# A change to a kernel

A Trainium2 kernel in Tile. Each change is traced through the code before it is run; then its result is given, and at the end why.

## The inputs

From the reference program:

~~~python
D_MODEL = 1024
BATCH = 1
SEQ = 1024
DEPTH = 1
PLE_DIM = 256
BRANCH_WIDTH = D_MODEL // 2
N_BRANCH = 3
FOX_HEAD_DIM = 64
FOX_HEADS = BRANCH_WIDTH // FOX_HEAD_DIM
FOX_WIDTH = FOX_HEADS * FOX_HEAD_DIM
FOX_BLOCK = 128
SC_WIDTH = BRANCH_WIDTH
SC_KERNEL = 3
DN_HEAD_DIM = 128
DN_HEADS = BRANCH_WIDTH // DN_HEAD_DIM
DN_WIDTH = DN_HEADS * DN_HEAD_DIM
DN_CONV = 4
DN_CHUNK = 64
D_FF = 128 * ((8 * D_MODEL // 3 + 127) // 128)
FFN_CONV = 3
EPS = 1e-6
IN_SIZES = (3 * FOX_WIDTH, FOX_HEADS, 3 * SC_WIDTH, 3 * DN_WIDTH, DN_HEADS, DN_HEADS, DN_WIDTH, N_BRANCH * D_MODEL)
IN_WIDTH = sum(IN_SIZES)
kernel_name = 'hybrid_fox_shortconv_gdn_parallel_block'
~~~

The reference program's inputs, by name, type and shape:

~~~text
x: float32 [1, 1024, 1024]
p: float32 [1, 1, 1024, 256]
g_mix: float32 [1, 1024]
w_in: float32 [1, 1024, 8208]
b_fox_f: float32 [1, 8]
fox_q_gain: float32 [1, 64]
fox_k_gain: float32 [1, 64]
sc_conv_w: float32 [1, 3, 512]
dn_conv_w: float32 [1, 4, 1536]
dn_a_log: float32 [1, 4]
dn_dt_bias: float32 [1, 4]
dn_norm_gain: float32 [1, 128]
w_branch: float32 [1, 3, 512, 1024]
w_o: float32 [1, 1024, 1024]
g_ffn: float32 [1, 1024]
w_up: float32 [1, 1024, 5632]
ffn_conv_w: float32 [1, 3, 5632]
w_down: float32 [1, 2816, 1024]
g_ple: float32 [1, 1024]
w_ple_gate: float32 [1, 1024, 1024]
w_ple: float32 [1, 256, 1024]
~~~

## The kernel

This version passes the check below. Parts that the changes do not touch are left out, as marked.

~~~python
from contextlib import ExitStack, contextmanager
import concourse.bass as bass
import concourse.tile as tile
from concourse import mybir
from concourse._compat import with_exitstack
F32 = mybir.dt.float32
F32R = mybir.dt.float32r
AF = mybir.ActivationFunctionType
ALU = mybir.AluOpType
AX = mybir.AxisListType
P = 128
T = 1024
D = 1024
KT = D // P
NF = 22
EPS = 1e-6
BIG = 1e30
LOG2E = 1.4426950408889634
LN2_HI, LN2_LO = 0.693145751953125, 1.4286068203094172e-6
ROUND = 1.5 * 2**23
# ... lines 21 to 26 stand in the diff
        "fox": [["", "", "", "s"],
                ["k", "gs", "", ""],
                ["", "", "", ""],
                ["", "v", "", ""],
                ["ks", "", "k", "k"],
                ["", "", "g", ""],
                ["", "", "", "s"],
                ["v", "s", "g", ""]]}
NB = (slice(0, 512), slice(512, 1024))
C_G1, C_G2, C_G3, C_QG, C_KG, C_SC, C_DN, C_NG, C_FF = 0, 8, 16, 24, 25, 26, 38, 86, 87
NCOL = C_FF + 132
U_FQ, U_FK, U_FV, U_SB, U_SC, U_SV, U_DN, U_Z, U_GT = 0, 4, 8, 12, 16, 20, 24, 36, 40
@with_exitstack
def hybrid_block(ctx: ExitStack, tc: tile.TileContext, I, out, dbg=None):
    nc = tc.nc
    dbg = dbg or {}
    V, S, G, Q = nc.vector, nc.scalar, nc.gpsimd, nc.sync
    uid = [0]
    def nm(s):
        uid[0] += 1
        return f"{s}_{uid[0]}"
    cp = ctx.enter_context(tc.tile_pool(name="cp", bufs=1))
    wp = ctx.enter_context(tc.tile_pool(name="wp", bufs=2))
    xp = ctx.enter_context(tc.tile_pool(name="xp", bufs=16))
    dr = ctx.enter_context(tc.tile_pool(name="dr", bufs=1, space=bass.MemoryType.DRAM))
    scopes, homes = [], {}
    @contextmanager
    def phase(name, psum=None, **roles):
        with ExitStack() as es:
            def pool(n, **k):
                return es.enter_context(tc.tile_pool(name=n, bufs=1, reuse_waits="tile", **k))
            sb = pool(name)
            ps = pool(name + "p", space=bass.MemoryType.PSUM) if psum else None
            old = dict(homes)
            homes.update({r: (sb, n) for r, n in roles.items()})
            homes.update({r: (ps, n) for r, n in (psum or {}).items()})
            scopes.append(sb)
            yield
            scopes.pop()
            homes.clear()
            homes.update(old)
    def pt(tag, bufs, w=512, dt=F32):
        pool, n = homes.setdefault(tag, (scopes[-1], bufs))
        return pool.tile([P, w], dt, tag=tag, name=nm(tag), bufs=n)
    def bank(role):
        pool, n = homes[role]
        return pool.tile([P, 512], F32, tag=role, name=nm(role), bufs=n)
    def mmb():
        return bank("mm")
    def smb():
        return bank("sm")
    def evb():
        return bank("ev")
    def tmp(role="tmp", dt=F32, w=512):
        return pt(role if role in homes else "tmp", 0, 516, dt)[:, 0:w]
    def small(n):
        return cp.tile([P, 8], F32, tag="small", name=nm("small"), bufs=24)[:, 0:n]
    def const(shape, dt, name):
        return cp.tile(shape, dt, tag=name, name=name)
    S.preload_act_table_set("natural_log_exp_and_others")
    cst = const([P, 7, P], F32, "cst")
    cols = const([P, NCOL], F32, "cols")
    rows = const([P, 16], F32, "rows")
    Q.dma_start(cols, I["cols"])
    ident, Uf, maskI, maskS, caus, bdf, off32 = (cst[:, i, :] for i in range(7))
    ones_r = const([P, P], F32R, "ones_r")
# ... lines 93 to 114 stand in the diff
            for j in range(kts):
                h, l = mov[j]
                wh, wl = w[(koff + j) // 4]
                sl = slice((koff + j) % 4 * P, (koff + j) % 4 * P + P)
                mm(ps, wh[:, sl], h[:, NB[nb]], j == 0, False)
# ... lines 120 to 125 stand in the diff
        if t is None:
            t = tmp("t") if w == 512 else small(w)
        S.activation(t, ps, AF.Ln, scale=scale)
        S.activation(y, t, AF.Exp, scale=-0.5)
        S.activation(t, y, AF.Square)
        V.scalar_tensor_tensor(out=t, in0=t, scalar=(0.5 if neg else -0.5) * scale, in1=ps, op0=ALU.mult, op1=ALU.mult)
        return t, y
    def newton(o, t, y, neg=False):
        V.scalar_tensor_tensor(out=o, in0=t, scalar=-1.5 if neg else 1.5, in1=y, op0=ALU.add, op1=ALU.mult)
    def norm_operand(kt, x, c):
        h, l = (xp.tile([P, T], F32R, tag="xg", name=nm("xg")) for _ in range(2))
        for nb in range(2):
            S.activation(h[:, NB[nb]], x[:, NB[nb]], AF.Copy, scale=col(c + kt))
            V.scalar_tensor_tensor(out=l[:, NB[nb]], in0=x[:, NB[nb]], scalar=col(c + kt),
                                   in1=h.bitcast(F32)[:, NB[nb]], op0=ALU.mult, op1=ALU.subtract)
        return h, l
    def sumsq(acc, x, first, eng=(G, G)):
        for nb in range(2):
            if first:
                S.activation(acc[nb], x[:, NB[nb]], AF.Square)
            else:
                sq = tmp("sq")
                S.activation(sq, x[:, NB[nb]], AF.Square)
                eng[nb].tensor_tensor(out=acc[nb], in0=acc[nb], in1=sq, op=ALU.add)
    def make_rstd(acc):
        r = cp.tile([P, T], F32, tag="rs", name=nm("rs"))
        for nb in range(2):
            h, l = tmp("h", F32R), tmp("l", F32R)
            S.activation(h, acc[nb], AF.Copy)
            V.scalar_tensor_tensor(out=l, in0=acc[nb], scalar=D * EPS / P, in1=h.bitcast(F32),
                                   op0=ALU.add, op1=ALU.subtract)
            ps = smb()
            mm(ps, ones_r, h, True, False)
            mm(ps, ones_r, l, False, True)
            newton(r[:, NB[nb]], *rsqrt(ps, 1.0 / D))
        return r
    ydr = [[dr.tile([P, T], F32, tag=f"y{b}{j}", name=f"y{b}{j}") for j in range(4)] for b in range(3)]
    ydn = dr.tile([P, 4, T], F32, tag="ydn", name="ydn")
    qdr = dr.tile([P, 4, T], F32, tag="qdr", name="qdr")
    kdr = dr.tile([P, 4, T], F32, tag="kdr", name="kdr")
# ... lines 166 to 171 stand in the diff
                                          ("beta", "eG", "eGt", "kdx", "nbe", "ssqq"))
    bd_r = const([P, P], F32R, "bd_r")
    U_r = const([P, P], F32R, "U_r")
    early = {}
    def first_norm():
        ones_f = pt("ones_f", 1, P)
        V.memset(ones_f, 1.0)
        V.tensor_copy(ones_r, ones_f)
        wsr, wsp = pt("wsr", 1, P), pt("wsp", 1, 256, F32R)
        pair = wsp.rearrange("p (k t c) -> p k t c", t=2, c=16)
        Q.dma_start(wsr, I["wsm"])
        S.activation(pair[:, :, 0], wsr.rearrange("p (k c) -> p k c", c=16), AF.Copy)
        V.tensor_tensor(out=pair[:, :, 1], in0=wsr.rearrange("p (k c) -> p k c", c=16),
                        in1=pair[:, :, 0].bitcast(F32), op=ALU.subtract)
        acc = [pt("acc", 2) for _ in range(2)]
        xr, xg = [pt("xr", 8, T) for _ in range(KT)], []
        for kt in range(KT):
            Q.dma_start(xr[kt], I["xT"][kt])
            xg.append(norm_operand(kt, xr[kt], C_G1))
            if kt == 1:
                early[U_FQ] = wload(I["win"][U_FQ])
        Q.dma_start(cst, I["cst"])
        Q.dma_start(rows, I["rows"])
# ... lines 195 to 197 left out
        for nb in range(2):
            for kt in range(KT):
                h, l = xg[kt]
                for n, x in ((32, h), (16, l)) if kt == 0 else ((16, l), (32, h)):
                    mm(few[nb][:n], wsp[:, kt * 32 : kt * 32 + n], x[:, NB[nb]], kt == 0 and n == 32,
                       kt == KT - 1 and n == 32)
        for kt in range(KT):
            sumsq(acc, xr[kt], kt == 0, (V, G))
        return xg, make_rstd(acc), few
    def exp32(x):
        n, r, k = (pt(t, 1, x.shape[-1]) for t in ("en", "er", "Yz"))
        k = k.bitcast(mybir.dt.int32)
        V.tensor_scalar(out=x, in0=x, scalar1=87.0, scalar2=-87.0, op0=ALU.min, op1=ALU.max)
        V.tensor_scalar(out=n, in0=x, scalar1=LOG2E, scalar2=ROUND, op0=ALU.mult, op1=ALU.add)
        V.tensor_scalar(out=n, in0=n, scalar1=-ROUND, scalar2=None, op0=ALU.add)
        V.tensor_scalar(out=k, in0=n, scalar1=127.0, scalar2=None, op0=ALU.add)
        V.tensor_scalar(out=k, in0=k, scalar1=23, scalar2=None, op0=ALU.logical_shift_left)
        V.scalar_tensor_tensor(out=r, in0=n, scalar=-LN2_HI, in1=x, op0=ALU.mult, op1=ALU.add)
        V.scalar_tensor_tensor(out=r, in0=n, scalar=-LN2_LO, in1=r, op0=ALU.mult, op1=ALU.add)
        V.tensor_scalar(out=x, in0=r, scalar1=1.0 / 5040, scalar2=None, op0=ALU.mult)
        for c in (720, 120, 24, 6, 2, 1):
            V.scalar_tensor_tensor(out=x, in0=x, scalar=1.0 / c, in1=r, op0=ALU.add, op1=ALU.mult)
        V.scalar_tensor_tensor(out=x, in0=x, scalar=1.0, in1=k.bitcast(F32), op0=ALU.add, op1=ALU.mult)
    def few_logits(few):
        sm32 = pt("sm32", 1, T)
        for nb, ps in enumerate(few):
            V.tensor_tensor(out=sm32[:32, NB[nb]], in0=ps[:32], in1=rs[:32, NB[nb]], op=ALU.mult)
# ... lines 225 to 230 left out
        V.tensor_tensor(out=smt, in0=smt, in1=both[:, :, 1], op=ALU.add)
        return smt
    def scalars(smt):
# ... lines 234 to 241 left out
        V.scalar_tensor_tensor(out=Y[:, :, 0:8], in0=smt[:, :, 0:8], scalar=-1.0,
                               in1=rows[:, 0:8].unsqueeze(1).to_broadcast([P, 8, 8]),
                               op0=ALU.mult, op1=ALU.subtract)
        V.tensor_tensor(out=Y[:, :, 8:12], in0=smt[:, :, 12:16],
                        in1=rows[:, 8:12].unsqueeze(1).to_broadcast([P, 8, 4]), op=ALU.add)
        V.scalar_tensor_tensor(out=Ye, in0=Y, scalar=-1.0, in1=Y, op0=ALU.mult, op1=ALU.min)
# ... lines 248 to 251 left out
        V.tensor_scalar(out=z, in0=e, scalar1=2.0, scalar2=None, op0=ALU.add)
        V.reciprocal(z, z)
        V.scalar_tensor_tensor(out=z, in0=z, scalar=2.0, in1=e, op0=ALU.mult, op1=ALU.mult)
        V.scalar_tensor_tensor(out=q, in0=z, scalar=0.25, in1=z, op0=ALU.mult, op1=ALU.mult)
        V.tensor_scalar(out=a, in0=q, scalar1=1.0 / 17, scalar2=None, op0=ALU.mult)
        for c in (15, 13, 11, 9, 7, 5, 3):
            V.scalar_tensor_tensor(out=a, in0=a, scalar=1.0 / c, in1=q, op0=ALU.add, op1=ALU.mult)
        V.scalar_tensor_tensor(out=a, in0=a, scalar=1.0, in1=z, op0=ALU.add, op1=ALU.mult)
        V.scalar_tensor_tensor(out=y[:, 0:96], in0=y[:, 0:96], scalar=0.0, in1=a, op0=ALU.max, op1=ALU.add)
        lf = flat("er")
        V.tensor_scalar(out=byc(lf)[:, 0:8, :], in0=Y[:, :, 0:8].rearrange("p t c -> p c t"), scalar1=-1.0,
                        scalar2=None, op0=ALU.mult)
        V.scalar_tensor_tensor(out=byc(lf)[:, 8:12, :], in0=Y[:, :, 8:12].rearrange("p t c -> p c t"), scalar=-1.0,
                               in1=ye[:, 96:100].unsqueeze(2).to_broadcast([P, 4, 8]), op0=ALU.mult, op1=ALU.mult)
        lfh, lfl = (pt(n, 1, 96, F32R) for n in ("lfh", "lfl"))
        split(lfh, lfl, lf[:, 0:96])
        V.tensor_scalar(out=beta, in0=smt[:, :, 8:12].rearrange("p t c -> p c t"), scalar1=-80.0, scalar2=None,
                        op0=ALU.max)
        S.activation(beta, beta, AF.Exp, scale=-1.0)
        S.activation(beta, beta, AF.Ln, bias=1.0)
        S.activation(beta, beta, AF.Exp, scale=-1.0)
        ptot, pg = smb(), smb()
        for m, o in ((ones_r, ptot), (U_r, pg)):
            mm(o[:, 0:96], m, lfh, True, False)
            mm(o[:, 0:96], m, lfl, False, True)
# ... lines 277 to 279 left out
        for t in range(7):
            V.tensor_tensor(out=cpre[:, 0:8, t + 1], in0=cpre[:, 0:8, t], in1=tot[:, 0:8, t], op=ALU.add)
        V.tensor_tensor(out=gall, in0=pg[:, 0:96].rearrange("p (c t) -> p c t", t=8), in1=cpre, op=ALU.add)
# ... lines 283 to 286 left out
        Q.dma_start(cdr.rearrange("c (t i) -> (c t) i", i=P), gt[:96])
        S.activation(eG, Gc, AF.Exp)
        S.activation(eGt, tot[:, 8:12, :], AF.Exp)
        V.tensor_tensor(out=kdx, in0=tot[:, 8:12, :], in1=Gc, op=ALU.subtract)
        S.activation(kdx, kdx, AF.Exp)
        V.scalar_tensor_tensor(out=nbe, in0=eG, scalar=-1.0, in1=beta, op0=ALU.mult, op1=ALU.mult)
    def sq_sum(x, m, eps, q):
        h, l = tmp("h", F32R), tmp("l", F32R)
        S.activation(h, x, AF.Square)
        G.tensor_tensor(out=q, in0=x, in1=x, op=ALU.mult)
        V.scalar_tensor_tensor(out=l, in0=q, scalar=eps, in1=h.bitcast(F32), op0=ALU.add, op1=ALU.subtract)
        ps = evb()
        mm(ps, m, h, True, False)
        mm(ps, m, l, False, True)
        return ps
    def conv_in(nb, prev, k):
        cv = tmp("cv", w=516)
        if nb == 0:
            G.memset(cv[:, 0 : k - 1], 0.0)
        else:
            G.tensor_copy(cv[:, 0 : k - 1], prev[:, 512 : 512 + k - 1])
        return cv
    def conv_out(cv, c0, k):
        o = tmp("o")
        S.activation(o, cv[:, 0:512], AF.Copy, scale=col(c0))
        for i in range(1, k):
            V.scalar_tensor_tensor(out=o, in0=cv[:, i : i + 512], scalar=col(c0 + i), in1=o,
                                   op0=ALU.mult, op1=ALU.add)
        return o
    def short_conv(j):
        hold = {}
        def ev_sc(nb, ps):
            t = pt("sc", 3)
            V.tensor_tensor(out=t, in0=ps, in1=rs[:, NB[nb]], op=ALU.mult)
            hold["c", nb] = t
        def ev_sv(nb, ps):
            cv = conv_in(nb, hold.get(("cv", 0)), 3)
            hold["cv", nb] = cv
            t = cv[:, 2:514]
            V.tensor_tensor(out=t, in0=ps, in1=rs[:, NB[nb]], op=ALU.mult)
            G.tensor_tensor(out=t, in0=t, in1=hold["c", nb], op=ALU.mult)
            o = conv_out(cv, C_SC + 3 * j, 3)
            y = hold["c", nb]
            G.tensor_tensor(out=y, in0=o, in1=rs[:, NB[nb]], op=ALU.mult)
            hold["y", nb] = y
        def ev_sb(nb, ps):
            y = hold["y", nb]
            V.tensor_tensor(out=y, in0=ps, in1=y, op=ALU.mult)
            Q.dma_start(ydr[1][j][:, NB[nb]], y)
        def run(kind):
            u, f = {"c": (U_SC, ev_sc), "v": (U_SV, ev_sv), "b": (U_SB, ev_sb)}[kind]
            dense(wload(I["win"][u + j]), KT, xg, f)
        return run
    def fox_proj(j):
        def st():
            return pt("st", 10, T, F32R)
        qs, kh, kl, vs = [], [], [], []
        def evac_qk(isq):
            def f(nb, ps):
                s = NB[nb]
                u = tmp("o")
                V.tensor_tensor(out=u, in0=ps, in1=rs[:, s], op=ALU.mult)
                q = tmp("sg")
                t, y = rsqrt(sq_sum(u, bd_r, EPS, q), 1.0 if isq else 1.0 / 64, neg=isq, t=q)
                G.tensor_tensor(out=u, in0=u, in1=y, op=ALU.mult)
                newton(u, t, u, neg=isq)
                g = col(C_QG if isq else C_KG)
                def low(o, i, hi):
                    V.scalar_tensor_tensor(out=o, in0=u[i], scalar=g[i], in1=hi.bitcast(F32)[i, s],
                                           op0=ALU.mult, op1=ALU.subtract)
                for e in range(2):
                    a, b = slice(64 * e, 64 * e + 64), slice(64 - 64 * e, 128 - 64 * e)
                    if isq:
                        S.activation(qs[e][a, s], u[a], AF.Copy, scale=g[a])
                        low(qs[e][b, s], a, qs[e])
                    else:
                        S.activation(kh[e][a, s], u[a], AF.Copy, scale=g[a])
                        S.activation(kh[e][b, s], u[a], AF.Copy, scale=g[a])
                        low(kl[e][a, s], a, kh[e])
                        S.activation(kl[e][b, s], kl[e].bitcast(F32)[a, s], AF.Copy)
# ... lines 367 to 390 left out
        for nb in range(2):
# ... lines 392 to 394 left out
    def softmax(e, b, cb, cd, qs, kh, kl, vs):
        pr = []
        for s in range(2):
            qt = 2 * b + s
            n = (qt + 1) * P
            sp, mn, sm = [], small(4), small(4)
# ... lines 401 to 432 left out
    def weigh(j, e, b, pr, vs):
        a, b_ = slice(64 * e, 64 * e + 64), slice(64 - 64 * e, 128 - 64 * e)
        py = bank("py")
        def values(i, w, h, l):
            last = i == b
# ... lines 438 to 460 left out
        V.tensor_tensor(out=yt[a, 0:256], in0=py[a, 0:256], in1=yt[a, 256:512], op=ALU.add)
# ... lines 462 to 473 left out
    gdr = {}
    def sigmoid(o):
        sg = tmp("sg")
        V.tensor_scalar(out=sg, in0=o, scalar1=-80.0, scalar2=None, op0=ALU.max)
        S.activation(sg, sg, AF.Exp, scale=-1.0)
        S.activation(sg, sg, AF.Ln, bias=1.0)
        S.activation(sg, sg, AF.Exp, scale=-1.0)
        return sg
    def silu(o):
        sg = sigmoid(o)
        G.tensor_tensor(out=o, in0=o, in1=sg, op=ALU.mult)
        return sg
    def gate_tile(b, dt):
# ... lines 487 to 490 left out
        gdr[b, dt] = dr.tile([P, T], F32, tag=f"g{b}{dt}", name=f"g{b}{dt}")
# ... lines 492 to 499 left out
    def dn_tile(kind, h):
        hold = {}
        ki = "qkv".index(kind)
        def f(nb, ps):
            cv = conv_in(nb, hold.get(0), 4)
# ... lines 505 to 507 left out
            sg = silu(o)
# ... lines 509 to 520 left out
        S.activation(e, e, AF.Exp, scale=sign)
        return gb, e
    def dn_solve():
        A, TT = (pt(n, 1, 4096).rearrange("p (x j) -> p x j", j=P) for n in ("A", "TT"))
        G.memset(TT, 0.0)
        for c in range(8):
            _, ee = decay(c, maskS, ALU.max, -1.0)
# ... lines 528 to 537 left out
        for b in range(4):
            p = slice(32 * b, 32 * b + 32)
# ... lines 540 to 543 left out
        for r in range(1, 32):
# ... lines 545 to 547 left out
            V.tensor_reduce(out=TL[:, r, 0:r], in_=pv, axis=AX.X, op=ALU.add, negate=True)
        for b in range(4):
            p = slice(32 * b, 32 * b + 32)
            V.transpose(out=TT[p, :, p].rearrange("p x c -> p c x"), in_=TL[p].rearrange("p r c -> p c r"))
        Ac, Tc = ([x[:, 4 * c : 4 * c + 4, :] for c in range(8)] for x in (A, TT))
        Xs, ws, w2s = [], {}, {}
        def to64(c):
            Xt = pt("X", 8)
            G.memset(Xt, 0.0)
            for b in range(4):
                p = slice(32 * b, 32 * b + 32)
                V.transpose(out=chunk(Xt)[p, :, p], in_=Tc[c][p, :, p])
            Xs.append(Xt)
            A1 = pt("A1", 1)
            G.tensor_tensor(out=chunk(A1), in0=Ac[c], in1=cbc(off32), op=ALU.mult)
            pw = smb()
            for h in range(4):
                mm(pw[:, hs(h)], A1[:, hs(h)], Xt[:, hs(h)], True, True)
            ws[c] = pt("sw", 2)
            S.activation(ws[c], pw, AF.Copy)
        def add64(c):
            px, pt_ = smb(), smb()
            for h in range(4):
                mm(px[:, hs(h)], Tc[c][:, h, :], ws[c][:, hs(h)], True, True)
            for h in range(4):
                mm(pt_[:, hs(h)], ws[c][:, hs(h)], Tc[c][:, h, :], True, True)
            V.tensor_tensor(out=Xs[c], in0=Xs[c], in1=px, op=ALU.subtract)
            V.tensor_tensor(out=Tc[c], in0=Tc[c], in1=chunk(pt_), op=ALU.subtract)
        def to128(c):
            p2 = smb()
            for h in range(4):
                mm(p2[0:64, h * 64 : h * 64 + 64], Ac[c][64:128, h, 0:64], chunk(Xs[c])[64:128, h, 64:128], True, True)
            w2s[c] = pt("w2", 2, 256)
            S.activation(w2s[c][0:64], p2[0:64, 0:256], AF.Copy)
        def add128(c):
            p3 = smb()
            for h in range(4):
                f = slice(h * 64, h * 64 + 64)
                mm(p3[0:64, f], Tc[c][0:64, h, 0:64], w2s[c][0:64, f], True, True)
            S.activation(chunk(Xs[c])[0:64, :, 64:128], p3[0:64, 0:256].rearrange("p (h c) -> p h c", c=64),
                         AF.Copy, scale=-1.0)
        for k in range(11):
            for i, f in enumerate((to64, add64, to128, add128)):
# ... lines 591 to 593 left out
    def dn_prep(c):
        kc, qc, vc = pt("ks", 2), pt("qc", 2), pt("vc", 2)
        for t, d in ((kc, kdr), (qc, qdr), (vc, vdr)):
            Q.dma_start(chunk(t), d[:, :, hs(c)])
        kdt, bv, pd, qe = (pt(t, 2) for t in ("kdt", "bv", "pd", "qe"))
# ... lines 599 to 601 left out
        V.tensor_tensor(out=chunk(kdt), in0=chunk(pk_), in1=bc(kdx, c), op=ALU.mult)
# ... lines 603 to 605 left out
        V.tensor_tensor(out=chunk(bv), in0=chunk(pv_), in1=bc(beta, c), op=ALU.mult)
        S.activation(qe, qc, AF.Square)
        pq_ = evb()
        for h in range(4):
            mm(pq_[:, h : h + 1], qe[:, hs(h)], Uf[:, 127:128], True, True)
# ... lines 611 to 613 left out
        G.tensor_tensor(out=qe, in0=qe, in1=qc, op=ALU.mult)
        ps = evb()
        for h in range(4):
            mm(ps[:, hs(h)], kc[:, hs(h)], qc[:, hs(h)], True, True)
        V.tensor_tensor(out=pd, in0=ps, in1=et, op=ALU.mult)
        return kc, kdt, bv, pd, qe
    def dn_state(c, Sst, X, kc, kdt, bv, pd, qe):
        w = bv
        if c:
            w = pt("w", 1)
            pa = smb()
            for h in range(4):
                mm(pa[:, hs(h)], kc[:, hs(h)], Sst[:, hs(h)], True, True)
            for h in range(4):
                V.scalar_tensor_tensor(out=w[:, hs(h)], in0=pa[:, hs(h)], scalar=nbe[:, h, c : c + 1],
                                       in1=bv[:, hs(h)], op0=ALU.mult, op1=ALU.add)
        pvn = smb()
        for h in range(4):
            mm(pvn[:, hs(h)], X[:, hs(h)], w[:, hs(h)], True, True)
        vn = pt("vn", 2)
        S.activation(vn, pvn, AF.Copy)
# ... lines 635 to 637 left out
        for h in range(4):
            mm(pst_[:, hs(h)], kdt[:, hs(h)], vn[:, hs(h)], True, True)
# ... lines 640 to 642 left out
        else:
            for h in range(4):
                V.scalar_tensor_tensor(out=Sn[:, hs(h)], in0=Sst[:, hs(h)], scalar=eGt[:, h, c : c + 1],
                                       in1=pst_[:, hs(h)], op0=ALU.mult, op1=ALU.add)
        return vn, Sn
    def dn_out(c, Sst, vn, pd, qe):
        po = bank("po")
        for h in range(4):
            if c:
                mm(po[:, hs(h)], qe[:, hs(h)], Sst[:, hs(h)], True, False)
            mm(po[:, hs(h)], pd[:, hs(h)], vn[:, hs(h)], c == 0, True)
        so, s2, ro = small(4), small(4), small(4)
        for h in range(4):
            S.activation(dump(), po[:, hs(h)], AF.Square, accum_out=so[:, h : h + 1])
        V.tensor_scalar(out=s2, in0=ssq_q[:, :, c], scalar1=EPS, scalar2=P * EPS, op0=ALU.add, op1=ALU.mult)
        V.scalar_tensor_tensor(out=so, in0=so, scalar=1.0 / P, in1=s2, op0=ALU.mult, op1=ALU.add)
        newton(ro, *rsqrt(so, 1.0))
        o = pt("on", 1)
        V.tensor_tensor(out=chunk(o), in0=chunk(po), in1=ro.unsqueeze(2).to_broadcast(eb), op=ALU.mult)
# ... lines 662 to 665 left out
        S.activation(yo, pot, AF.Copy, scale=col(C_NG))
        Q.dma_start(ydn[:, :, hs(c)], chunk(yo))
# ... lines 668 to 673 left out
    def mark():
        marks.append(pe[0].ins)
    def filler(kinds, back=LAG):
        for k in kinds:
            if spare.get(k):
                with tc.issue_after(marks[max(0, len(marks) - 1 - back)]):
                    spare[k].pop(0)()
    with phase("fx", psum=dict(mm=MM, ev=1), cv=3, o=3, sg=2, h=1, l=1, y=1, sc=3,
               smt=1, Y=1, ye=1, en=1, er=1, Yz=1, Yq=1, lfh=1, lfl=1):
        with phase("f0", psum=dict(sm=4), tmp=8):
            xg, rs, few = first_norm()
            smt = few_logits(few)
        with phase("f1", psum=dict(sm=SM1, py=1, pq=PQ)):
# ... lines 687 to 693 left out
            for j in range(4):
                for e in range(2):
                    hd = attention_head(j, e)
                    for b in range(4):
# ... lines 698 to 703 left out
                        if j < 3 and e == 0 and b == 3:
                            proj.append(fox_proj(j + 1))
# ... lines 706 to 710 left out
        with phase("f2", psum=dict(sm=SM2, po=1), X=8, et=2):
            filler("kkkk")
            mark()
            with phase("f2s"):
# ... lines 715 to 718 left out
            with phase("f2t"):
                preps = [dn_prep(0), dn_prep(1)]
                Ss, vns = [None], []
                for c in range(9):
                    if c < 8:
                        vn, Sn = dn_state(c, Ss[c], Xs[c], *preps[c])
                        vns.append(vn)
                        Ss.append(Sn)
                        mark()
                    if c:
                        dn_out(c - 1, Ss[c - 1], vns[c - 1], *preps[c - 1][3:])
                    if 2 <= c + 1 < 8:
                        preps.append(dn_prep(c + 1))
# ... lines 732 to 871 stand in the diff
            for j in range(4):
                Q.dma_start(o[j], ydn[:, j, :] if b == 2 else ydr[b][j])
def layout(inputs):
    import numpy as np
    a = {k: np.asarray(v) for k, v in inputs.items()}
    f32 = np.float32
    def units(w, kt):
        m = w.shape[1] // P
        return np.ascontiguousarray(w.reshape(kt, P, m, P).transpose(2, 1, 0, 3).reshape(m, P, kt * P))
    w_in = a["w_in"][0]
    big = [w_in[:, 0:1536], w_in[:, 1544:3080], w_in[:, 3080:4616], w_in[:, 4624:8208]]
    small = np.concatenate([w_in[:, 1536:1544], w_in[:, 4616:4624]], axis=1)
    o = {}
    o["xT"] = np.ascontiguousarray(a["x"][0].T.reshape(KT, P, T))
    o["pT"] = np.ascontiguousarray(a["p"][0, 0].T.reshape(2, P, T))
    o["win"] = np.concatenate([units(w, KT) for w in big], axis=0)
    o["wsm"] = np.ascontiguousarray(small.reshape(KT, P, 16).transpose(1, 0, 2).reshape(P, KT * 16))
    wb = a["w_branch"][0].reshape(3, 4, P, 4, 2, P)
    o["wbr"] = np.ascontiguousarray(wb.transpose(0, 3, 2, 4, 1, 5).reshape(12, P, 1024))
    o["wo"] = units(a["w_o"][0], KT)
    o["wup"] = units(a["w_up"][0], KT)
    wd = a["w_down"][0].reshape(NF, P, 4, 2, P)
    o["wdn"] = np.ascontiguousarray(np.concatenate(
        [wd[f0:f1].transpose(1, 2, 3, 0, 4).reshape(P, -1) for f0, f1 in GROUPS], axis=1))
    o["wpg"] = units(a["w_ple_gate"][0], KT)
    wp = a["w_ple"][0].reshape(2, P, 2, 4, P)
    o["wple"] = np.ascontiguousarray(wp.transpose(2, 1, 3, 0, 4).reshape(2, P, 1024))
    def cols(v):
        return v.reshape(-1, P).T
    def taps(w):
        k, c = w.shape
        return w.reshape(k, c // P, P).transpose(2, 1, 0).reshape(P, -1)
    o["cols"] = np.ascontiguousarray(np.concatenate([
        cols(a["g_mix"][0]), cols(a["g_ffn"][0]), cols(a["g_ple"][0]),
        cols(np.concatenate([a["fox_q_gain"][0]] * 2)), cols(np.concatenate([a["fox_k_gain"][0]] * 2)),
        taps(a["sc_conv_w"][0]), taps(a["dn_conv_w"][0]), cols(a["dn_norm_gain"][0]), taps(a["ffn_conv_w"][0]),
    ], axis=1))
    row = np.concatenate([a["b_fox_f"][0], a["dn_dt_bias"][0], a["dn_a_log"][0]])
    o["rows"] = np.ascontiguousarray(np.broadcast_to(row, (P, 16)))
    i, j = np.arange(P)[:, None], np.arange(P)[None, :]
    z = f32(0)
    o["cst"] = np.stack([
        (i == j).astype(f32), (i <= j).astype(f32),
        np.where(j >= i, f32(BIG), f32(-BIG)), np.where(j < i, f32(-BIG), f32(BIG)), np.where(j <= i, z, f32(BIG)),
        (i // 64 == j // 64).astype(f32),
        ((i // 64 == j // 64) & (i // 32 == j // 32 + 1)).astype(f32),
    ], axis=1).astype(f32)
    return o
def kernel(**inputs):
    import numpy as np
# ... lines 922 to 928 stand in the diff
        hybrid_block(tc, I, out)
    r = run_bass_kernel_spmd(nc, [arrays], core_ids=[0])
    got = np.asarray(r.results[0]["outT"])
    return np.ascontiguousarray(got.reshape(D, T).T).reshape(1, T, D)
~~~

## The check

Each version is built for the chip and then run in the instruction-level simulator with its race detector on. The run must end, and the outputs must be finite and agree with the reference within bounds. A version can fail by a data race, a semaphore race, a deadlock, NaN or inf, wrong values, a read of memory that it has not written, or a refusal by the build. The simulator fills memory that was never written with NaN and refuses most reads of bytes that still belong to an earlier tile. Tile gives a tile its slot at its first write; tiles of one tag take their slots in the order in which the code first writes them, while other ready work may be reordered; a deadlock over slots is found when the kernel is built. The race detector takes semaphore waits and drains, with what follows from them, as order. Queue order serves between TensorE's matmuls and transposes, except in the row-tile case below; on another engine it does not order a compute instruction's write after an earlier compute instruction's read, whatever the distance. It also counts as data races, when nothing orders them, two engines on one PSUM bank and 32-partition quadrant, reads included; two matmuls from different row tiles of one tiling mode into one bank and quadrant; and two Pool instructions in which different Q7 cores both read or both write the same 16 partitions, the cores being counted from each operand's start partition. A wait on an engine's compute instruction covers its earlier compute instructions. Most reads of SBUF or PSUM bytes last written under another tensor's name are refused, padding included.

## Change 1, to the kernel above

~~~diff
--- before.py
+++ after.py
@@ -21,6 +21,8 @@
 GROUPS = [(0, 4), (4, 8), (8, 12), (12, 16), (16, 19), (19, 22)]
 TC_ARGS = dict(schedule_with_timeline_sim=True)
 LAG, NDVE, WPOOL = 5, 1, 1
+WR, WO, SUMS, SUBS = 2, 5, "gvgv", "vvvvvvg"
+PLAIN = 2
 MM, PQ, SM1, SM2 = 2, 2, 2, 4
 PLAN = {"start": "kgs", "tail": "", "solve": "zzzzzvvvv",
         "steps": ["zs", "sz", "zs", "s", "s", "ks", "g", "sgs", "gs"],
@@ -93,22 +95,25 @@
     def col(i):
         return cols[:, i : i + 1]
     pe = [None]
-    def mm(o, l, r, start, stop):
-        pe[0] = nc.tensor.matmul(o, lhsT=l, rhs=r, start=start, stop=stop)
+    def mm(o, l, r, start, stop, more=False):
+        pe[0] = nc.tensor.matmul(o, lhsT=l, rhs=r, start=start, stop=stop, skip_group_check=more)
     def split(h, l, x, eng=None):
         S.activation(h, x, AF.Copy)
         (eng or V).tensor_tensor(out=l, in0=x, in1=h.bitcast(F32), op=ALU.subtract)
     weng = [G if WPOOL else V]
+    def wraw(src, n=1024):
+        wr = wp.tile([P, 1024], F32, tag="wr", name=nm("wr"), bufs=WR)
+        Q.dma_start(wr[:, :n], src)
+        return wr
+    def wsplit(x, eng):
+        m = x.shape[-1]
+        w = wp.tile([P, 1024], F32R, tag="wo", name=nm("wo"), bufs=WO)
+        h, l = w[:, 0:m], w[:, 512 : 512 + m]
+        split(h, l, x, eng)
+        return h, l
     def wload(src, n=1024, eng=None):
-        wr = wp.tile([P, 1024], F32, tag="wr", name=nm("wr"), bufs=2)
-        Q.dma_start(wr[:, :n], src)
-        parts = []
-        for c in range(0, n, 512):
-            m = min(512, n - c)
-            h, l = (wp.tile([P, 512], F32R, tag=t, name=nm(t), bufs=3) for t in ("wh", "wl"))
-            split(h[:, :m], l[:, :m], wr[:, c : c + m], eng or weng[0])
-            parts.append((h, l))
-        return parts
+        wr = wraw(src, n)
+        return [wsplit(wr[:, c : min(c + 512, n)], eng or weng[0]) for c in range(0, n, 512)]
     def dense(w, kts, mov, evac, koff=0):
         for nb in range(2):
             ps = mmb()
@@ -120,6 +125,79 @@
                 mm(ps, wh[:, sl], l[:, NB[nb]], False, False)
                 mm(ps, wl[:, sl], h[:, NB[nb]], False, j == kts - 1)
             evac(nb, ps)
+    def product(ps, w, xs, more=False):
+        wh, wl = w
+        for j, x in enumerate(xs):
+            sl = slice(j * P, j * P + P)
+            h, l = x[:, 0:512], x[:, 512:1024]
+            mm(ps, wh[:, sl], h, j == 0 and not more, False, more)
+            mm(ps, wh[:, sl], l, False, False, more)
+            mm(ps, wl[:, sl], h, False, j == len(xs) - 1, more)
+    def operand(x, new):
+        o = new()
+        split(o[:, 0:512], o[:, 512:1024], x)
+        return o
+    def moving_sums(b1, b2, new, eng):
+        x11, x12, x21, x22 = b1[:, NB[0]], b1[:, NB[1]], b2[:, NB[0]], b2[:, NB[1]]
+        t3, t2, t4 = (pt("u", 4) for _ in range(3))
+        for e, o, x, y in zip(eng, (t3, x12, t2, t4), (x22, x12, x22, x21), (x12, x11, x12, t2)):
+            (G if e == "g" else V).tensor_tensor(out=o, in0=x, in1=y, op=ALU.subtract)
+        return {6: operand(t2, new), 5: operand(x12, new), 7: operand(t3, new), 4: operand(t4, new)}
+    def wpair(src, n=1024):
+        w = pt("wq", 3, 1024)
+        Q.dma_start(w[:, :n], src)
+        return w
+    def stationary(a, b, m):
+        a11, a12, a21, a22 = a[:, 0:m], a[:, m : 2 * m], b[:, 0:m], b[:, m : 2 * m]
+        s1, s2, s3, s4 = (pt("ws", 3)[:, 0:m] for _ in range(4))
+        for e, o, x, y, op in zip(SUMS, (s1, s2, s3, s4), (a21, s1, a11, a12), (a22, a11, a21, s2), (ALU.add,) + (ALU.subtract,) * 3):
+            (G if e == "g" else V).tensor_tensor(out=o, in0=x, in1=y, op=op)
+        return {k: lambda x=x, e=e: wsplit(x, G if e == "g" else V)
+                for k, x, e in zip((1, 4, 2, 6, 3, 7, 5), (a11, a22, a12, s2, s4, s3, s1), SUBS)}
+    def seven(pairs, xs):
+        old = None
+        for new in [*pairs, None]:
+            if new:
+                w, (c11, c12, c21, c22), done = new()
+                a, b, c = mmb(), mmb(), mmb()
+                s1, u2, v = pt("u", 4), pt("u", 4), pt("u", 4)
+                product(a, w[1](), xs[1])
+                S.activation(s1, a, AF.Copy)
+            if old:
+                oa, ob, ou2, ow, o12, o21, odone = old
+                product(oa, ow[3](), xs[3], True)
+                S.activation(o12, oa, AF.Copy)
+            if new:
+                product(c, w[2](), xs[2])
+                V.tensor_tensor(out=c11, in0=c, in1=s1, op=ALU.add)
+            if old:
+                product(ob, ow[4](), xs[4], True)
+                V.tensor_tensor(out=o21, in0=ob, in1=ou2, op=ALU.add)
+                odone()
+            if new:
+                product(a, w[6](), xs[6], True)
+                S.activation(u2, a, AF.Copy)
+                product(b, w[7](), xs[7])
+                product(a, w[5](), xs[5], True)
+                S.activation(v, a, AF.Copy)
+                V.tensor_tensor(out=c22, in0=b, in1=v, op=ALU.add)
+                old = a, b, u2, w, c12, c21, done
+    def plain(ws, xs, outs):
+        ps = [mmb() for _ in range(4)]
+        ws = [w() for w in ws]
+        for k in range(8):
+            kt, half = k // 2, k % 2
+            for m in range(2):
+                wh, wl = ws[2 * m + half]
+                sl = slice(kt * P, kt * P + P)
+                for nb in range(2):
+                    x = xs[half, nb][kt]
+                    h, l, o = x[:, 0:512], x[:, 512:1024], ps[2 * m + nb]
+                    mm(o, wh[:, sl], h, k == 0, False)
+                    mm(o, wh[:, sl], l, False, False)
+                    mm(o, wl[:, sl], h, False, k == 7)
+        for o, p in zip(outs, ps):
+            S.activation(o, p, AF.Copy)
     def rsqrt(ps, scale, neg=False, t=None):
         w = ps.shape[-1]
         y = tmp("y") if w == 512 else small(w)
@@ -166,6 +244,8 @@
     zdr = dr.tile([P, 4, T], F32, tag="zdr", name="zdr")
     cdr = dr.tile([12, T], F32, tag="cdr", name="cdr")
     vdr = dr.tile([P, 4, T], F32, tag="vdr", name="vdr")
+    x2dr, pdr = ([dr.tile([P, T], F32, tag=f"{n}{k}", name=f"{n}{k}") for k in range(8)] for n in ("x2d", "pd"))
+    adr = [dr.tile([P, T], F32, tag=f"ad{f}", name=f"ad{f}") for f in range(NF)]
     gall = const([P, 12, 8], F32, "gall")
     Gc = gall[:, 8:12, :]
     beta, eG, eGt, kdx, nbe, ssq_q = (const([P, 4, 8], F32, n) for n in
@@ -732,140 +812,173 @@
                     filler(PLAN["steps"][c], 1)
                 filler("zzzz" + "s" * 12, 0)
     weng[0] = V
+    def xgt():
+        return xp.tile([P, T], F32R, tag="xg", name=nm("xg"))
     def big(dt=F32):
-        return pt("a", 19, T, dt)
-    with phase("me", psum=dict(mm=4, sm=2), tmp=10):
-        merged = [big() for _ in range(8)]
-        mh = []
-        for bi, b in enumerate((1, 0, 2)):
-            ys = []
-            for j in range(4):
-                yr, h, l = big(), big(F32R), big(F32R)
-                Q.dma_start(yr, ydr[b][j] if b < 2 else ydn[:, j, :])
-                if b == 2:
-                    zr = big()
-                    Q.dma_start(zr, zdr[:, j, :])
-                    G.tensor_tensor(out=yr, in0=yr, in1=zr, op=ALU.mult)
-                split(h, l, yr)
-                ys.append((h, l))
-            for d2 in range(4):
-                sgs = {}
-                for dt in (2 * d2, 2 * d2 + 1):
+        return pt("a", 16, T, dt)
+    with phase("la", psum=dict(mm=6, sm=2), a=16):
+        with phase("me", tmp=9, sg=4, yr=6):
+            def yr():
+                return pt("yr", 6, T)
+            for b in (1, 0, 2):
+                for dt in range(8):
                     if (b, dt) in gdr:
+                        continue
+                    gdr[b, dt] = dr.tile([P, T], F32, tag=f"g{b}{dt}", name=f"g{b}{dt}")
+                    def ev_g(nb, ps, b=b, dt=dt):
+                        g = tmp()
+                        V.tensor_tensor(out=g, in0=ps, in1=rs[:, NB[nb]], op=ALU.mult)
+                        S.activation(g, g, AF.Sigmoid)
+                        Q.dma_start(gdr[b, dt][:, NB[nb]], g)
+                    dense(wload(I["win"][U_GT + 8 * b + dt]), KT, xg, ev_g)
+            merged = [big() for _ in range(8)]
+            for bi, b in enumerate((1, 0, 2)):
+                ys = []
+                for j in range(4):
+                    y, h, l = yr(), xgt(), xgt()
+                    Q.dma_start(y, ydr[b][j] if b < 2 else ydn[:, j, :])
+                    if b == 2:
+                        zr = yr()
+                        Q.dma_start(zr, zdr[:, j, :])
+                        G.tensor_tensor(out=y, in0=y, in1=zr, op=ALU.mult)
+                    split(h, l, y)
+                    ys.append((h, l))
+                for d2 in range(4):
+                    sgs = {}
+                    for dt in (2 * d2, 2 * d2 + 1):
                         for nb in range(2):
                             sgs[dt, nb] = pt("sg", 4)
                             Q.dma_start(sgs[dt, nb], gdr[b, dt][:, NB[nb]])
-                        continue
-                    def ev_g(nb, ps, dt=dt):
-                        sg = pt("sg", 4)
-                        V.tensor_tensor(out=sg, in0=ps, in1=rs[:, NB[nb]], op=ALU.mult)
-                        S.activation(sg, sg, AF.Sigmoid)
-                        sgs[dt, nb] = sg
-                    dense(wload(I["win"][U_GT + 8 * b + dt]), KT, xg, ev_g)
-                w = wload(I["wbr"][4 * b + d2])
-                for dt in (2 * d2, 2 * d2 + 1):
-                    def ev_b(nb, ps, dt=dt):
-                        m = merged[dt][:, NB[nb]]
-                        if bi == 0:
-                            V.tensor_tensor(out=m, in0=ps, in1=sgs[dt, nb], op=ALU.mult)
-                            return
-                        t = sgs[dt, nb]
-                        V.tensor_tensor(out=t, in0=ps, in1=t, op=ALU.mult)
-                        G.tensor_tensor(out=m, in0=m, in1=t, op=ALU.add)
-                    dense(w, 4, ys, ev_b, koff=4 * (dt % 2))
-        for dt in range(8):
-            h = xp.tile([P, T], F32R, tag="xg", name=nm("xg"))
-            l = big(F32R)
-            for nb in range(2):
-                split(h[:, NB[nb]], l[:, NB[nb]], merged[dt][:, NB[nb]])
-            mh.append((h, l))
-        x2 = [big() for _ in range(8)]
-        acc = [tmp() for _ in range(2)]
-        xg2 = []
-        for dt in range(8):
-            Q.dma_start(x2[dt], I["xT"][dt])
-            def ev_o(nb, ps, dt=dt):
-                V.tensor_tensor(out=x2[dt][:, NB[nb]], in0=ps, in1=x2[dt][:, NB[nb]], op=ALU.add)
-            dense(wload(I["wo"][dt]), KT, mh, ev_o)
-            sumsq(acc, x2[dt], dt == 0)
-            xg2.append(norm_operand(dt, x2[dt], C_G2))
-        rs2 = make_rstd(acc)
-        acts = {}
-        def up(f):
-            hold = {}
-            def evac(half):
-                def g(nb, ps):
-                    cv = conv_in(nb, hold.get((half, 0)), 3)
-                    hold[half, nb] = cv
-                    V.tensor_tensor(out=cv[:, 2:514], in0=ps, in1=rs2[:, NB[nb]], op=ALU.mult)
-                    o = conv_out(cv, C_FF + 3 * (half * NF + f), 3)
-                    if half == 0:
-                        sg = pt("sg", 4)
-                        S.activation(sg, o, AF.Sigmoid)
-                        G.tensor_tensor(out=sg, in0=o, in1=sg, op=ALU.mult)
-                        hold["a", nb] = sg
-                    else:
-                        if nb == 0:
-                            acts[f] = big(F32R), big(F32R)
-                        V.tensor_tensor(out=o, in0=o, in1=hold["a", nb], op=ALU.mult)
-                        h, l = acts[f]
-                        split(h[:, NB[nb]], l[:, NB[nb]], o)
-                return g
-            dense(wload(I["wup"][f]), KT, xg2, evac(0))
-            dense(wload(I["wup"][NF + f]), KT, xg2, evac(1))
-        def down(f0, f1):
-            n = f1 - f0
-            for d2 in range(4):
-                c0 = f0 * 1024 + d2 * 256 * n
-                w = wload(I["wdn"][:, c0 : c0 + 256 * n], 256 * n)
-                for dt in (2 * d2, 2 * d2 + 1):
-                    def ev(nb, ps, dt=dt):
-                        V.tensor_tensor(out=x2[dt][:, NB[nb]], in0=ps, in1=x2[dt][:, NB[nb]], op=ALU.add)
-                    dense(w, n, [acts[f] for f in range(f0, f1)], ev, koff=n * (dt % 2))
-        for f0, f1 in GROUPS:
-            for f in range(f0, f1):
-                up(f)
-            down(f0, f1)
-        acc = [tmp() for _ in range(2)]
-        xg3 = []
-        for dt in range(8):
-            sumsq(acc, x2[dt], dt == 0)
-            xg3.append(norm_operand(dt, x2[dt], C_G3))
-        rs3 = make_rstd(acc)
-        ph = []
-        for k in range(2):
-            pr_, h, l = big(), big(F32R), big(F32R)
-            Q.dma_start(pr_, I["pT"][k])
-            split(h, l, pr_)
-            ph.append((h, l))
-        for dt in range(8):
-            if dt % 4 == 0:
-                wple = wload(I["wple"][dt // 4])
-            last = dt == 7
-            parts = {}
-            def finish(nb, g, other):
-                V.tensor_tensor(out=g, in0=other, in1=g, op=ALU.mult)
-                V.tensor_tensor(out=g, in0=g, in1=x2[dt][:, NB[nb]], op=ALU.add)
-                Q.dma_start(out[dt][:, NB[nb]], g)
-            def ev_p(nb, ps):
-                if last:
-                    return finish(nb, parts[nb], ps)
-                parts[nb] = pt("sg", 4)
-                S.activation(parts[nb], ps, AF.Copy)
-            def ev_f(nb, ps, dt=dt):
-                g = tmp()
-                V.tensor_tensor(out=g, in0=ps, in1=rs3[:, NB[nb]], op=ALU.mult)
-                S.activation(g, g, AF.Sigmoid)
-                if last:
-                    parts[nb] = g
-                else:
-                    finish(nb, g, parts[nb])
-            def ple():
+                    w = wload(I["wbr"][4 * b + d2])
+                    for dt in (2 * d2, 2 * d2 + 1):
+                        def ev_b(nb, ps, dt=dt):
+                            m = merged[dt][:, NB[nb]]
+                            if bi == 0:
+                                V.tensor_tensor(out=m, in0=ps, in1=sgs[dt, nb], op=ALU.mult)
+                                return
+                            t = sgs[dt, nb]
+                            V.tensor_tensor(out=t, in0=ps, in1=t, op=ALU.mult)
+                            G.tensor_tensor(out=m, in0=m, in1=t, op=ALU.add)
+                        dense(w, 4, ys, ev_b, koff=4 * (dt % 2))
+            mh = []
+            for dt in range(8):
+                h, l = big(F32R), xgt()
+                for nb in range(2):
+                    split(h[:, NB[nb]], l[:, NB[nb]], merged[dt][:, NB[nb]])
+                mh.append((h, l))
+            acc = [tmp() for _ in range(2)]
+            x2s = []
+            for dt in range(8):
+                x2 = big()
+                Q.dma_start(x2, I["xT"][dt])
+                def ev_o(nb, ps):
+                    V.tensor_tensor(out=x2[:, NB[nb]], in0=ps, in1=x2[:, NB[nb]], op=ALU.add)
+                dense(wload(I["wo"][dt]), KT, mh, ev_o)
+                sumsq(acc, x2, dt == 0, (V, G))
+                Q.dma_start(x2dr[dt], x2)
+                x2s.append(x2)
+            rs2 = make_rstd(acc)
+            ph = []
+            for k in range(2):
+                pr_, h, l = yr(), pt("yr", 6, T, F32R), pt("yr", 6, T, F32R)
+                Q.dma_start(pr_, I["pT"][k])
+                split(h, l, pr_)
+                ph.append((h, l))
+            for dt in range(8):
+                if dt % 4 == 0:
+                    wple = wload(I["wple"][dt // 4])
+                def ev_p(nb, ps, dt=dt):
+                    t = tmp()
+                    S.activation(t, ps, AF.Copy)
+                    Q.dma_start(pdr[dt][:, NB[nb]], t)
                 dense(wple, 2, ph, ev_p, koff=2 * (dt % 4))
-            def gate():
+        with phase("up"):
+            def taps(cv, c0):
+                o = pt("o", 3, T)
+                S.activation(o, cv[:, 0:T], AF.Copy, scale=col(c0))
+                for i in (1, 2):
+                    V.scalar_tensor_tensor(out=o, in0=cv[:, i : i + T], scalar=col(c0 + i), in1=o,
+                                           op0=ALU.mult, op1=ALU.add)
+                return o
+            stored = []
+            def padded():
+                cs = pt("cg", 2, T + 4), pt("cw", 2, T + 4)
+                for c in cs:
+                    G.memset(c[:, 0:2], 0.0)
+                return cs
+            def spans(*cs):
+                return [c[:, 2 + 512 * nb : 514 + 512 * nb] for c in cs for nb in range(2)]
+            def gated(f, cg, cv):
+                o = taps(cg, C_FF + 3 * f)
+                sg = cg[:, 2 : T + 2]
+                S.activation(sg, o, AF.Sigmoid)
+                G.tensor_tensor(out=sg, in0=o, in1=sg, op=ALU.mult)
+                o = taps(cv, C_FF + 3 * (NF + f))
+                V.tensor_tensor(out=o, in0=o, in1=sg, op=ALU.mult)
+                stored.append(Q.dma_start(adr[f], o).ins)
+            def up(f):
+                w = stationary(wpair(I["wup"][f]), wpair(I["wup"][NF + f]), 512)
+                cg, cv = padded()
+                return w, spans(cg, cv), lambda: gated(f, cg, cv)
+            halves = {(h, nb): [] for h in range(2) for nb in range(2)}
+            for k in range(4):
+                for h in range(2):
+                    x = x2s[k + 4 * h]
+                    V.scalar_tensor_tensor(out=x, in0=x, scalar=col(C_G2 + k + 4 * h), in1=rs2, op0=ALU.mult, op1=ALU.mult)
+                    for nb in range(2):
+                        halves[h, nb].append(operand(x[:, NB[nb]], xgt))
+            xs = {1: halves[0, 0], 2: halves[1, 0], 3: halves[1, 1], 4: [], 5: [], 6: [], 7: []}
+            for f in range(PLAIN):
+                cg, cv = padded()
+                wa, wb = wpair(I["wup"][f]), wpair(I["wup"][NF + f])
+                plain([lambda x=x: wsplit(x, V) for x in (wa[:, 0:512], wa[:, 512:1024], wb[:, 0:512], wb[:, 512:1024])],
+                      halves, spans(cg, cv))
+                gated(f, cg, cv)
+                for k in (2 * f, 2 * f + 1):
+                    for i, t in moving_sums(x2s[k], x2s[k + 4], lambda: big(F32R), "vvvv").items():
+                        xs[i].append(t)
+            seven([lambda f=f: up(f) for f in range(PLAIN, NF)], xs)
+        with phase("do", tmp=8, sg=4):
+            acts = {}
+            def act(f):
+                r, h, l = pt("ar", 4, T), xgt(), xgt()
+                Q.dma_start(r, adr[f])
+                split(h, l, r)
+                acts[f] = h, l
+            x2 = [big() for _ in range(8)]
+            def down(f0, f1):
+                n = f1 - f0
+                for d2 in range(4):
+                    c0 = f0 * 1024 + d2 * 256 * n
+                    w = wload(I["wdn"][:, c0 : c0 + 256 * n], 256 * n)
+                    for dt in (2 * d2, 2 * d2 + 1):
+                        if f0 == 0:
+                            with tc.issue_after(stored[-1]):
+                                Q.dma_start(x2[dt], x2dr[dt])
+                        def ev(nb, ps, dt=dt):
+                            V.tensor_tensor(out=x2[dt][:, NB[nb]], in0=ps, in1=x2[dt][:, NB[nb]], op=ALU.add)
+                        dense(w, n, [acts[f] for f in range(f0, f1)], ev, koff=n * (dt % 2))
+            for f0, f1 in GROUPS:
+                for f in range(f0, f1):
+                    act(f)
+                down(f0, f1)
+            acc = [tmp() for _ in range(2)]
+            xg3 = []
+            for dt in range(8):
+                sumsq(acc, x2[dt], dt == 0)
+                xg3.append(norm_operand(dt, x2[dt], C_G3))
+            rs3 = make_rstd(acc)
+            for dt in range(8):
+                def ev_f(nb, ps, dt=dt):
+                    part = pt("sg", 4)
+                    Q.dma_start(part, pdr[dt][:, NB[nb]])
+                    g = tmp()
+                    V.tensor_tensor(out=g, in0=ps, in1=rs3[:, NB[nb]], op=ALU.mult)
+                    S.activation(g, g, AF.Sigmoid)
+                    V.tensor_tensor(out=g, in0=part, in1=g, op=ALU.mult)
+                    V.tensor_tensor(out=g, in0=g, in1=x2[dt][:, NB[nb]], op=ALU.add)
+                    Q.dma_start(out[dt][:, NB[nb]], g)
                 dense(wload(I["wpg"][dt]), KT, xg3, ev_f)
-            for part in (gate, ple) if last else (ple, gate):
-                part()
     for n, o in dbg.items():
         if n.startswith("y"):
             b = int(n[1])
@@ -922,7 +1035,7 @@
     import concourse.bacc as bacc
     from concourse.bass_utils import run_bass_kernel_spmd
     arrays = layout(inputs)
-    nc = bacc.Bacc("TRN2", target_bir_lowering=False, num_devices=1)
+    nc = bacc.Bacc("TRN2", target_bir_lowering=False, num_devices=1, dynamic_dma_scratch_size=1024)
     I = {n: nc.dram_tensor(n, a.shape, F32, kind="ExternalInput").ap() for n, a in arrays.items()}
     out = nc.dram_tensor("outT", (KT, P, T), F32, kind="ExternalOutput").ap()
     with tile.TileContext(nc, **TC_ARGS) as tc:
~~~

### Trace

1. Inventory, in diff order.
- Constants: `WR, WO, SUMS, SUBS` and `PLAIN = 2`.
- `mm` gains `more`, passed as `skip_group_check`.
- `wload` is rebuilt on `wraw`/`wsplit`. Tags `wh`/`wl` (3 x 2 KiB each) become `wo` (5 x 4 KiB).
- New helpers: `product`, `operand`, `moving_sums` (tag `u`, 4), `wpair` (tag `wq`, 3), `stationary` (tag `ws`, 3), `seven`, `plain`.
- New DRAM tiles: `x2dr`, `pdr`, `adr`.
- The tail becomes phase `la` (mm 6, sm 2, `a` 16) holding `me`, `up` and `do`.
- `dynamic_dma_scratch_size=1024`.

2. `wsplit` indices. `h, l = w[:, 0:m], w[:, 512 : 512 + m]`. For n=1024 there are two pieces of 512. For the 3-wide groups n=768, giving m=512 and m=256. `dense` then reaches `koff + j` = 5, so `w[1]` columns 128:256, within m. Five `wo` tiles hold two whole weights and one half, against one and a half before, so the earlier phases lose no room in flight.

3. Are the seven products the right algebra? `moving_sums` gives t3 = x22-x12, x12 := x12-x11, t2 = x22-x12(new), t4 = x21-t2. The engines are "vvvv", and t3 reads x12 before it is overwritten. `stationary` gives s1 = a21+a22, s2 = s1-a11, s3 = a11-a21, s4 = a12-s2. With P4 = a22·t4 (sign already turned): c11 = P1+P2, u2 = P1+P6, c22 = P7+(P1+P6+P5), c12 = (P1+P6+P5)+P3, c21 = P7+P4+u2. These are Winograd's forms. The key order `(1, 4, 2, 6, 3, 7, 5)` against `(a11, a22, a12, s2, s4, s3, s1)` matches, and so does `spans` order: cg0, cg1, cv0, cv1.

4. PSUM accumulation across reads. `product(a, w[1](), xs[1])` starts with start=True. `S.activation(s1, a, AF.Copy)` reads it, then `product(a, w[6](), xs[6], True)` continues with start False. The Trainium skill's PSUM page says a ScalarE or VectorE access leaves the written bits alone, a matmul without the first flag adds where the bit is set, and a synchronised read of a partial sum is allowed. Each role tile fills its own bank, so another group's start cannot clear these bits. Tile orders the PE write after the read. This closes.

5. PSUM slots in `seven`. At a middle trip oa and ob are live with new a, c, b: five of six. The old c is freed by `out=c11`. In the last trip (`None`) only the old branches run. `plain` takes 4, and its second call waits for two evacuations. No cycle.

6. Tag `ws` has 3 slots but `stationary` makes four tiles. Does s4 hang? First trip: s1, s2, s3 fill the slots and s4 must wait. s1 is released by w[5], s2 by s4 and w[6], s3 by w[7]. The split for w[7] needs s3 and a `wo` slot, neither depending on s4. Other ready Vector work may pass the waiting s4, so w[7] goes and s4 takes its slot. s4 is split as w[3] only in the next trip.

7. Middle trip of the same tag. s4(n-1) holds one slot, s1(n) and s2(n) two more, s3(n) waits for w[3](n-1). That split follows w[1](n) in the `wo` order, and w[1] needs only a11. Then w[7](n) frees s3 for s4(n). `wo` order is w1(n), w3(n-1), w2(n), w4(n-1), w6, w7, w5, each consumed by a product written right after it. The chain has no return edge.

8. Tag `wq`, 3 slots, two per f. In trip n+1 wb(n) lives until w[4](n), beside wa(n+1) and wb(n+1): three. wa(n) ends with w[2](n) and s4(n), both independent of trip n+1. wa(n+2) takes wb(n)'s slot later. Tag `u`: old u2 with s1, then u2 and v, fits 4.

9. Tag `a`, 16 slots. Merged 8 plus `mh` h 8 fill it; x2s take merged's slots after its splits, and the h slots free after the `wo` products. `moving_sums` makes 16 operands. Before k=3: 12 operands plus x2s[3] and x2s[7], 14 in all. Is 18 needed? x2s[7] is last read by t4, computed before `operand` is called. The 13th and 14th operands then bring the count to 15; the split of x12 ends x2s[3], leaving 14; the last two make 16. It fits exactly, with no wait on a later tile.

10. Tag `xg`, 16 slots: old xg ends at the gate products, `ys` takes 8 per branch, `mh` l takes 8, then `halves` takes 16 after the `wo` products. In `do`, `act` takes 8 per group after `seven` ends. `yr`: the two `ph` triples take exactly six.

11. Never-written reads. `padded` memsets columns 0:2; spans write 2:514 and 514:1026; `taps` reads `i : i + T` up to 1026 of 1028. `adr[f]` is fully stored by `gated` for f = 0..21. `x2dr` is stored before x2s is normalised in place; Tile orders that write after the DMA read. `gdr` is filled for all 24 before use. The list `stored` is nonempty at `issue_after`; the x2 loads merely queue after the last store, which depends on nothing in `do`.

12. SBUF in `up`, bytes per partition: xg 65536, `a` 65536, wp 8192+20480, u 8192, ws 6144, wq 12288, cg and cw 4x4128=16512, o 12288; printed cp tiles 3584+896+64+512+4096+768+384+768+512+512=12096. Total 227264. With 224 KiB = 229376 less 1024 scratch, about 228,200 remain: about 900 spare. `me` (51488 of its own) and `do` (41216) are smaller than `up` (55424). Consts in left-out lines cannot be seen. Earlier phases grow by 8192 and gain 15360. All printed DMAs are on the sync queue, so the Pool ring is unused there.

13. Engine legality: all `G` operands are SBUF tiles starting at partition 0; each Vector op with PSUM has one PSUM input; PSUM is read by S or V only. Rounding in the sums stays near fp32 since each operand is split high and low.

14. Weighing: no certain fault appears. Residual risks are the tight space and the four-in-three `ws` tag. The riskiest new access is s4's first write, closed by `product(b, w[7](), xs[7])`, whose split frees s3 without s4. A pass is forecast.

Verdict before the run: it passes the check (chance of passing: 77 in 100).

### Result

The version passed the check. It also gave the right result on a Trainium2 chip.

## Why change 1 passed

A near version deadlocked:

~~~text
DeadlockException: Deadlock detected!
Tile wr_2663_14490 (needed by I-14491, InstDMACopy from kernel.py::106) is waiting for a slot of tag 'wr' of pool 'wp' (bufs=2); all of that tag's slots are held by wr_2649_14358, wr_2656_14424.
Tile a_2168_11399 (needed by I-11400, InstActivation from kernel.py::101) is waiting for a slot of tag 'a' of pool 'la' (bufs=16); all of that tag's slots are held by a_2038_10712, a_2133_11200, a_2134_11203, a_2135_11206, a_2136_11209, a_2139_11218, a_2140_11221, a_2141_11224, a_2142_11227, a_2159_11372, a_2160_11375, a_2161_11378, a_2162_11381, a_2165_11390, a_2166_11393, a_2167_11396.
[cut]
~~~

From that version to this one:

~~~diff
--- before.py
+++ after.py
@@ -140,8 +140,8 @@
     def moving_sums(b1, b2, new, eng):
         x11, x12, x21, x22 = b1[:, NB[0]], b1[:, NB[1]], b2[:, NB[0]], b2[:, NB[1]]
-        t3, t2 = pt("u", 4), pt("u", 4)
-        for e, o, x, y in zip(eng, (t3, x12, t2, x21), (x22, x12, x22, x21), (x12, x11, x12, t2)):
+        t3, t2, t4 = (pt("u", 4) for _ in range(3))
+        for e, o, x, y in zip(eng, (t3, x12, t2, t4), (x22, x12, x22, x21), (x12, x11, x12, t2)):
             (G if e == "g" else V).tensor_tensor(out=o, in0=x, in1=y, op=ALU.subtract)
-        return {6: operand(t2, new), 5: operand(x12, new), 7: operand(t3, new), 4: operand(x21, new)}
+        return {6: operand(t2, new), 5: operand(x12, new), 7: operand(t3, new), 4: operand(t4, new)}
     def wpair(src, n=1024):
         w = pt("wq", 3, 1024)
@@ -901,4 +901,5 @@
                                            op0=ALU.mult, op1=ALU.add)
                 return o
+            stored = []
             def padded():
                 cs = pt("cg", 2, T + 4), pt("cw", 2, T + 4)
@@ -915,5 +916,5 @@
                 o = taps(cv, C_FF + 3 * (NF + f))
                 V.tensor_tensor(out=o, in0=o, in1=sg, op=ALU.mult)
-                Q.dma_start(adr[f], o)
+                stored.append(Q.dma_start(adr[f], o).ins)
             def up(f):
                 w = stationary(wpair(I["wup"][f]), wpair(I["wup"][NF + f]), 512)
@@ -953,5 +954,6 @@
                     for dt in (2 * d2, 2 * d2 + 1):
                         if f0 == 0:
-                            Q.dma_start(x2[dt], x2dr[dt])
+                            with tc.issue_after(stored[-1]):
+                                Q.dma_start(x2[dt], x2dr[dt])
                         def ev(nb, ps, dt=dt):
                             V.tensor_tensor(out=x2[dt][:, NB[nb]], in0=ps, in1=x2[dt][:, NB[nb]], op=ALU.add)
~~~

The tightest place is tag `a`: 16 slots, and the four `moving_sums` calls end with exactly 16 live operands. Before k=3 there are 12 operands plus `x2s[3]` and `x2s[7]`. The line that keeps it right writes t4 into a `u` tile: `(t3, x12, t2, t4)`. The last read of `x2s[7]` is then a subtract that needs no `a` slot, so 13 are live. Two operands make 15, the split of `x12` ends `x2s[3]`, and the last two make 16.

The near version wrote `x21` in place and called `operand(x21, new)`, so `x2s[7]` had to live until operand 4 was split. The count went 14, 16, then 15, then 16 with operand 7, and operand 4 needed a 17th slot whose release waited on operand 4 itself.

The message fits. `a_2168_11399` waits in an InstActivation. The holders include a_2165 to a_2167 and three groups of four, fifteen in all, plus `a_2038_10712`, likely `x2s[7]`. The `wr` wait is likely a follow-on. The `issue_after` lines do not touch this cycle; their effect alone is not run.

The deciding rule, slots released only after the last access, comes from the code and the message.

The trace in hindsight. Step 9 decided it: "x2s[7] is last read by t4, computed before `operand` is called", with counts 14, 15, 14, 16.

Step 10 is false in two details. "`act` takes 8 per group": the last two groups, (16, 19) and (19, 22), take 6. "after `seven` ends": the four `halves[0, 1]` tiles are absent from `xs` and free after the last `plain`, so some `xg` slots open earlier.

Step 8 counted `u` only in `seven`; `moving_sums` takes three of its four per call.

Step 12 adds up to 227264 with about 900 spare, but its total holds printed tiles only, and constants in left-out lines could not be counted; the pass settles that space suffices. It also settles the `ws` doubt of steps 6 and 7, which step 14 ranked above tag `a`.

To carry over. When new tiles replace old ones inside one full tag, count live slots at the last trip and check that no source's last read itself needs a new slot of that tag when all its slots are held.
